# A change to a kernel

A Trainium2 kernel in raw Bass. Each change is traced through the code before it is run; then its result is given, and at the end why.

## The inputs

From the reference program:

~~~python
D_MODEL = 1024
BATCH = 1
SEQ = 256
DEPTH = 1
HEAD_DIM = 64
N_HEADS_TOTAL = D_MODEL // HEAD_DIM
N_HEADS_MOBA = N_HEADS_TOTAL // 2
N_HEADS_SWA = N_HEADS_TOTAL - N_HEADS_MOBA
N_KV_SWA = 2
GQA_GROUP = N_HEADS_SWA // N_KV_SWA
MIX_WIDTH = N_HEADS_TOTAL * HEAD_DIM
MOBA_BLOCK = 256
MOBA_TOPK = 3
MOBA_QCHUNK = 16
SWA_WINDOW = 128
N_BUCKETS = 32
MAX_DISTANCE = 128
D_FF = 4 * D_MODEL
EPS = 1e-6
W_A = N_HEADS_MOBA * HEAD_DIM
W_QB = N_HEADS_SWA * HEAD_DIM
W_KVB = N_KV_SWA * HEAD_DIM
D_IN = 3 * W_A + W_QB + 2 * W_KVB
MLSTM_HEADS = 4
MLSTM_DH = 128
MLSTM_W = MLSTM_HEADS * MLSTM_DH
MLSTM_CHUNK = 128
CONV_W = 5
N_MGATES = 4 * MLSTM_HEADS
DIFF_HEADS = 4
DIFF_DH = 64
DIFF_DV = 2 * DIFF_DH
DIFF_QK_W = DIFF_HEADS * 2 * DIFF_DH
DIFF_W = DIFF_HEADS * DIFF_DV
Q_BLOCK = 128
OFF_MQ = 0
OFF_MK = OFF_MQ + MLSTM_W
OFF_MV = OFF_MK + MLSTM_W
OFF_MO = OFF_MV + MLSTM_W
OFF_MG = OFF_MO + MLSTM_W
OFF_DQ = OFF_MG + N_MGATES
OFF_DK = OFF_DQ + DIFF_QK_W
N_BRANCH = 2
def setup_inputs(seed=0):
    out = dict(first_inputs(seed))
    for name, value in second_inputs(seed + 1).items():
        if name != "x":
            out[name + "_2"] = value
    return out
def setup_inputs(seed=0):
    import zlib
    import numpy as np
    out = dict(_drawn_inputs(seed))
    spreads = {}
    factors = {'sinks': 6.57,
     'b1': 4.704,
     'b2': 8.0,
     'norm_mix_g_2': 6.773,
     'conv_b_2': 8.0,
     'mlstm_norm_g_2': 8.0,
     'diff_lam_2': 5.033,
     'diff_norm_g_2': 8.0,
     'norm_ffn_g_2': 8.0,
     'norm_f_g_2': 5.704}
    for name, (base, spread) in spreads.items():
        noise = np.random.default_rng([zlib.crc32(name.encode()), seed]).standard_normal(out[name].shape)
        drawn = base * np.exp(spread * noise) if base else spread * noise
        out[name] = __import__('jax').numpy.asarray(drawn.astype(out[name].dtype))
    for name, factor in factors.items():
        out[name] = (out[name] * factor).astype(out[name].dtype)
    return out
~~~

## The kernel

This version passes the check below. Parts that the changes do not touch are left out, as marked.

~~~python
from contextlib import ExitStack
import math
import numpy as np
import concourse.bass as bass
from concourse import mybir
ALU = mybir.AluOpType
ACT = mybir.ActivationFunctionType
AX_X = mybir.AxisListType.X
F32 = mybir.dt.float32
BF16 = mybir.dt.bfloat16
F32R = mybir.dt.float32r
P = 128
S = 256
D = 1024
NT = S // P
KD = D // P
HD = 64
# ... lines 18 to 22 left out
MW = 512
# ... lines 24 to 32 left out
SLOT = 2048
RING = 12
N_ADA0, N_WIN, N_ADA12, N_WOUT, N_W1, N_W2, N_MIX2, N_GATES2, N_UP, N_WOUT2 = 8, 9, 16, 4, 16, 16, 14, 8, 4, 4
PRELUDE = N_ADA0 + N_WIN + N_ADA12 + N_WOUT + N_W1 + N_W2 + N_MIX2 + N_GATES2 + N_UP + N_WOUT2
# ... lines 37 to 41 left out
RING_P = 6
MLP_HALF = N_W1 // 2
G_ADA0 = 0
G_WIN = G_ADA0 + N_ADA0
G_ADA12 = G_WIN + N_WIN
G_WOUT = G_ADA12 + N_ADA12
G_MLP = G_WOUT + N_WOUT
G_MIX2 = G_MLP + N_W1 + N_W2
G_GATES2 = G_MIX2 + N_MIX2
G_UP = G_GATES2 + N_GATES2
# ... lines 52 to 58 stand in the diff
    return G_MLP + 2 * MLP_HALF * (i // MLP_HALF) + i % MLP_HALF
def g_w2(i):
    return g_w1(i) + MLP_HALF
C_IDENT = 0
# ... lines 63 to 70 left out
B_CONVW, B_CONVB, B_NMIX, B_NFFN, B_MLN, B_DNG, B_ROWS = 0, 40, 48, 56, 64, 68, 69
# ... lines 72 to 85 left out
    half = BUCKETS // 2
# ... lines 87 to 92 left out
def build_program(nc, A, out, bias_scratch):
    with ExitStack() as ctx:
        def sb(name, shape, dt=F32):
            return ctx.enter_context(nc.sbuf_tensor(name, shape, dt))
        def sems(text):
            return [ctx.enter_context(nc.semaphore(n)) for n in text.split()]
# ... lines 99 to 104 left out
        hR = nc.alloc_sbuf_tensor_at("hR", [P, 2, KD, S], F32R, offset=ring_at + 4 * (RING_P + 4) * SLOT)
        fR = nc.alloc_sbuf_tensor_at("fR", [P, 2, 2 * MLP_HALF, S], F32R, offset=arena_at)
# ... lines 107 to 116 left out
        xres = sb("xres", [P, NT, D])
        xres_at = nc.sbuf_base - 4 * NT * D
        hT = sb("hT", [P, KD, S])
        hT_at = nc.sbuf_base - 4 * KD * S
        ybuf = sb("ybuf", [P, NT, D])
        work = sb("work", [P, NT, D])
        gather_hi = nc.alloc_sbuf_tensor_at("gather_hi", [P, NT, D], F32R, offset=nc.sbuf_base - 8 * NT * D)
        gather_lo = nc.alloc_sbuf_tensor_at("gather_lo", [P, NT, D], F32R, offset=nc.sbuf_base - 4 * NT * D)
        cols = sb("cols", [P, A_ROWS + B_ROWS])
        colA = cols[:, 0:A_ROWS]
        colB = cols[:, A_ROWS:A_ROWS + B_ROWS]
        ones = sb("ones", [P, P])
# ... lines 129 to 135 stand in the diff
        selx = sb("selx", [P, S])
        ccol = sb("ccol", [P, KD])
        cact = sb("cact", [P, KD])
        modcol = sb("modcol", [P, 3, 4, 4])
        fold = sb("fold", [P, 2, KD])
        sinkbc = sb("sinkbc", [P, 8])
# ... lines 142 to 163 left out
        G1 = view(12032, D)
        G2 = view(13056, D)
        b2bc = view(14080, D)
# ... lines 167 to 185 left out
        wg = view(9760, KD, 100)
# ... lines 187 to 197 left out
        best8 = router_s[0:EXPERTS, 64:96].rearrange("p (n m) -> p n m", n=4)
        aff_s = router_s[:, 96:104]
        gfinal = ybuf[:, 0, :]
        expert_rows = nc.alloc_sbuf_tensor_at("expert_rows", [P, 4, 512], F32, offset=xres_at)
# ... lines 202 to 207 stand in the diff
        slot_rounded, slot_split_dve, slot_split_pool = sems("slot_rounded slot_split_dve slot_split_pool")
        (slots_used, ident_in, consts_in, c_in, x_in, rows_in, rows_in_pool, late_in, mg_in, ones_set, cols_turned, cols_set, bias_rows, bias_row_set,
         bias_stored, bias_in, bias_copied, c_acted, crep_set, bg_in, gfinal_in) = sems(
            "slots_used ident_in consts_in c_in x_in rows_in rows_in_pool late_in mg_in ones_set cols_turned cols_set bias_rows bias_row_set "
            "bias_stored bias_in bias_copied c_acted crep_set bg_in gfinal_in")
        modrow_set, mod_turned, modcol_set, folded, g_spread, g_ready = sems(
            "modrow_set mod_turned modcol_set folded g_spread g_ready")
        dve_chain, act_chain, pool_chain = sems("dve_chain act_chain pool_chain")
        win_out = sems("win_out_dve win_out_act")
# ... lines 217 to 224 stand in the diff
            "gate_rows gate_rows_set gate_ln gate_m gate_em gate_cols gate_cols_set pads_set wg_set "
            "bmg_set conv_set qk_set lam_dots lam_exps lam_set")
        (unit_scored, unit_read, unit_arg, unit_exp, unit_comb, unit_turned, unit_T, unit_out, raw_set,
         gates_out) = sems(
            "unit_scored unit_read unit_arg unit_exp unit_comb unit_turned unit_T unit_out raw_set gates_out")
        osig_set, gsig_set, var2_set, root2_set, factors2_set, diff_normed, mixed = sems(
            "osig_set gsig_set var2_set root2_set factors2_set diff_normed mixed")
        (logit16, negmax16, exp16, aff_set, aff_rows, best_set, left_set, taken_set, rank_set, rank_cols, sel_set, sel_rest_set,
         weighted_set, seeded, gathered, xe_out) = sems(
            "logit16 negmax16 exp16 aff_set aff_rows best_set left_set taken_set rank_set rank_cols sel_set sel_rest_set "
            "weighted_set seeded gathered xe_out")
        gather_rounded, gather_split = sems("gather_rounded gather_split")
        pairs_used, selx_turned, selx_ready, silu_set, hid_set, hid_turned, hidT_set, ye_set, scattered_first, scattered = sems(
            "pairs_used selx_turned selx_ready silu_set hid_set hid_turned hidT_set ye_set scattered_first scattered")
        final_set, out_stored = sems("final_set out_stored")
        squared, root_set = sems("squared root_set")
        N1, POST1, N2, POST2, N3, N4, NLAST = range(7)
        normed, turned = sems("normed turned")
        placed = sems("placed_dve placed_act")
        act_rounded, act_split = sems("act_rounded act_split")
        att_rounded, att_split, ff_split = sems("att_rounded att_split ff_split")
        T1, T2, T3, TBRANCH, T4 = range(5)
        TMIXED = 4
        def slot(g):
            return ring[:, g % RING_P, :]
        def arrived(eng, g):
            eng.wait_ge(loaded[g % RING_P], 16 * (g // RING_P + 1))
        def used(g):
            return g + 1
        def pieces(g):
            at = SLOT // 4 if g in BY_POOL else SLOT // 2
# ... lines 256 to 261 left out
        def round_slot(eng, g):
            n = SPLIT.index(g)
            arrived(eng, g)
            if n >= 2:
                eng.wait_ge(slots_used, used(SPLIT[n - 2]))
            for piece in pieces(g):
                nc.scalar.activation(halves(g, 0)[:, piece], slot(g)[:, piece], ACT.Copy).then_inc(slot_rounded, 1)
        def residue_slot(eng, by, g):
            n = SPLIT.index(g)
            sem = slot_split_pool if g in BY_POOL else slot_split_dve
            arrived(eng, g)
            for i, piece in enumerate(pieces(g)):
                eng.wait_ge(slot_rounded, 2 * n + i + 1)
                by.tensor_tensor(halves(g, 1)[:, piece], slot(g)[:, piece], halves(g, 0)[:, piece], ALU.subtract)\
                    .then_inc(sem, 1)
        def after(g, k=2):
            return SPLIT[SPLIT.index(g) + k]
# ... lines 279 to 300 left out
        def k8(g):
            return slot(g).rearrange("p (k n) -> p k n", k=KD)
# ... lines 303 to 313 left out
        for half in range(2):
# ... lines 315 to 322 left out
        for half in range(2):
# ... lines 324 to 330 left out
        def _(sp):
            sp.dma_start(xres[:, :, :], A["x"][0].rearrange("(t p) d -> p t d", p=P)).then_inc(x_in, 16)
            for g, (dst, src) in enumerate(loads):
                if g >= RING_P:
                    if g - RING_P in SPLIT:
                        split_done(sp, g - RING_P)
                    else:
                        sp.wait_ge(slots_used, used(g - RING_P))
                sp.dma_start(dst(g), src).then_inc(loaded[g % RING_P], 16)
            gate_up = [A[n][0].rearrange("e (p h k) n -> e h p (k n)", p=P, h=2) for n in ("w_gate_e_2", "w_up_e_2")]
            down = A["w_down_e_2"][0].rearrange("e (q p c) n -> e q p (c n)", q=4, p=P)
            for u in range(EXPERTS * UNITS_EACH):
                e, kind, b = u // UNITS_EACH, u % UNITS_EACH, u % BUFFERS
                if u == 0:
                    sp.wait_ge(normed, 2 * TBRANCH + 2)
# ... lines 346 to 349 left out
                if u == 3:
                    sp.wait_ge(slots_used, PRELUDE)
# ... lines 352 to 356 left out
                for half, sem in enumerate((unit_loaded[b], second_loaded[b])):
# ... lines 358 to 361 left out
            for t in range(NT):
                for half in range(2):
                    c = slice(512 * half, 512 * (half + 1))
                    sp.wait_ge(final_set, 2 * t + half + 1)
                    sp.dma_start(out[0, t * P:(t + 1) * P, c], work[:, t, c]).then_inc(out_stored, 16)
            sp.wait_ge(out_stored, 16 * 2 * NT)
        @block.tensor
# ... lines 369 to 379 stand in the diff
            def channels_out(o, w, cols, acts, ks):
                for n, (kw, ka) in enumerate(ks):
                    mm = product(o, [x[:, kw, cols] for x in w], [acts[:, part, ka, :] for part in range(2)], "weights",
                                 n == 0, n == len(ks) - 1)
                return mm
            def tokens_out(o, w, cols, t):
                for k in range(KD):
                    mm = product(o, [x[:, k, cols] for x in w], [hR[:, part, k, t * P:(t + 1) * P] for part in range(2)],
                                 "tokens", k == 0, k == KD - 1)
                return mm
            ALL_K = [(k, k) for k in range(KD)]
            def weights_still(g, bank):
                w = parts(g, KD)
# ... lines 393 to 413 stand in the diff
                    mm = nc.tensor.matmul(PS[32 * j:32 * j + 32, bank, :], crep[:, k, :],
                                          slot(g)[:, 512 * j:512 * (j + 1)], start=(k == 0), stop=(k == 7),
                                          tile_position=(0, 32 * j))
                mm.then_inc(slots_used, 1)
            def turn_mod(r, bank):
# ... lines 419 to 430 left out
            turn(PS[:, 0, A_ROWS:A_ROWS + B_ROWS], rowsB[:, :], B_ROWS).then_inc(cols_turned, 1)
            pe.wait_ge(modrow_set, 1)
            turn_mod(0, 3)
            pe.wait_ge(act_split, 2 * T1 + 2)
# ... lines 435 to 470 left out
            def turn_probs(h):
# ... lines 472 to 477 left out
                turn(PS[:, b, S:S + P], probs[:, h % 2, P:S]).then_inc(probs_turned, 1)
# ... lines 479 to 502 left out
            turn_mod(2, 1)
            pe.wait_ge(probsT_set, HEADS)
            for n, (r, j, bank) in enumerate([(1, 0, 2), (1, 1, 3), (2, 2, 6), (2, 3, 7)]):
# ... lines 506 to 539 stand in the diff
                if i in (4, 5, 10, 11, 12, 13):
                    tokens_still(G_MIX2 + i, i % 4)
                else:
                    weights_still(G_MIX2 + i, i % 4)
# ... lines 544 to 658 left out
            for e in range(EXPERTS):
# ... lines 660 to 687 left out
                for q in range(4):
# ... lines 689 to 692 left out
                    for c in range(4):
                        for half in range(2):
                            at = 2 * half + c % 2
# ... lines 696 to 701 left out
                for t in range(NT):
                    for half in range(2):
                        mm = nc.tensor.matmul(PS[:, 4 + 2 * t + half, :], selx[64 * half:64 * half + 64, t * P:(t + 1) * P],
                                              ye[64 * half:64 * half + 64, :], start=False, stop=False,
                                              skip_group_check=True, tile_position=(64 * half, 0))
                    mm.then_inc((scattered_first, scattered)[t], 1)
        @block.vector
        def _(dve):
            V = nc.vector
            then = Chain(dve, dve_chain)
            def factor(n, t):
# ... lines 713 to 738 stand in the diff
            dve.wait_ge(c_acted, 1)
            V.tensor_copy(crep[:, :, :], cact[:, :].unsqueeze(2).to_broadcast([P, KD, 32])).then_inc(crep_set, 1)
            norm(N1)
            dve.wait_ge(cols_turned, 1)
            V.tensor_copy(cols[:, :], PS[:, 0, 0:A_ROWS + B_ROWS]).then_inc(cols_set, 1)
            dve.wait_ge(cols_set, 1)
            def mod_columns(r, bank):
                dve.wait_ge(mod_turned, r + 1)
                V.tensor_tensor(modcol[:, r, :, :], PS[:, bank, :].rearrange("p (q j i) -> p j q i", q=4, j=4)[:, :, :, 0],
                                colA[:, A_BADA + 16 * r:A_BADA + 16 * (r + 1)].rearrange("p (j q) -> p j q", j=4),
                                ALU.add).then_inc(modcol_set, 1)
# ... lines 750 to 755 left out
            dve.wait_ge(slots_used, used(G_ADA0 + 7))
# ... lines 757 to 797 left out
            for h in range(HEADS + 3):
# ... lines 799 to 811 left out
                if 1 <= h <= HEADS:
# ... lines 813 to 821 left out
                    if g == 7:
                        dve.wait_ge(slots_used, used(G_ADA12 + 7))
                        V.tensor_copy(modrow[:, 1, :], PS[:, 6, :]).then_inc(modrow_set, 1)
                if h >= 4 and h % 2 == 0:
                    att_residue(h // 2 - 2)
            dve.wait_ge(slots_used, used(G_ADA12 + 15))
            V.tensor_copy(modrow[:, 2, :], PS[:, 7, :]).then_inc(modrow_set, 1)
# ... lines 829 to 869 stand in the diff
                    if i >= 2:
                        dve.wait_ge(w1_out, i - 1)
                    for m in range(2):
# ... lines 873 to 879 stand in the diff
                                    fR[:, 0, c:c + 2, :].rearrange("p m s -> p (m s)"), ALU.subtract).then_inc(ff_split, 1)
# ... lines 881 to 896 stand in the diff
            dve.wait_ge(pads_set, 2)
            V.tensor_scalar(R[:, 0, :], PS[0:36, 4, 0:S], bmg[0:36, :], None, ALU.add)
            then(V.tensor_scalar(R[:, 1, :], PS[64:100, 4, 0:S], bmg[64:100, :], None, ALU.add))
            V.scalar_tensor_tensor(R[:, 2, :], R[:, 1, :], -1.0, R[:, 1, :], ALU.mult, ALU.min).then_inc(gate_rows_set, 1)
            def gate_scans():
# ... lines 902 to 904 left out
                for part, way in ((0, 1), (32, -1)):
# ... lines 906 to 910 left out
                    V.tensor_tensor(r[:, 7, :], r[:, 3, :], r[:, 5, :], ALU.add).then_inc(gate_m, 1)
# ... lines 912 to 1062 left out
            for half in range(2):
                for br in range(2):
# ... lines 1065 to 1072 left out
                    dst = (hflat[:, 1024 * half:1024 * (half + 1)], work[:, half, :])[br]
# ... lines 1074 to 1154 left out
        def _(act):
            N = nc.scalar
            then = Chain(act, act_chain)
# ... lines 1158 to 1160 left out
            for at, n, name in ((B_CONVB, 8, "conv_b_2"), (B_NMIX, 8, "norm_mix_g_2"),
                                (B_NFFN, 8, "norm_ffn_g_2"), (B_MLN, 4, "mlstm_norm_g_2"), (B_DNG, 1, "diff_norm_g_2")):
                act.dma_start(rowsB[at:at + n, :], A[name][0].rearrange("(c p) -> c p", p=P)).then_inc(rows_in, 16)
            def everywhere(row, n):
                return bass.AP(row.tensor, row.offset, [[0, P], [1, n]])
            def late_loads():
# ... lines 1167 to 1175 left out
                for part, at in ((0, 0), (64, 4), (32, 8), (96, 12)):
                    act.dma_start(bmg[part:part + 4, :], A["b_mgate_2"][0, at:at + 4]
                                  .rearrange("(a b) -> a b", b=1)).then_inc(mg_in, 16)
                act.dma_start(b2bc, everywhere(A["b2"], D)).then_inc(late_in, 16)
                act.dma_start(G1, everywhere(A["norm_gains"][0, 1], D)).then_inc(late_in, 16)
                act.dma_start(G2, everywhere(A["norm_gains"][0, 3], D)).then_inc(late_in, 16)
            def root(n, t, src, junk):
                N.activation(junk[:, t, :], src[:, t, :], ACT.Square, accum_out=stats[:, n, t:t + 1]).then_inc(squared, 1)
# ... lines 1184 to 1189 stand in the diff
                for t in range(NT):
# ... lines 1191 to 1208 stand in the diff
            act.wait_ge(ones_set, 2)
            roots(N1, xres, work)
            act.wait_ge(cols_set, 1)
            act.wait_ge(folded, 1)
            shift1 = modcol[:, 0, 0:2, :].rearrange("p j q -> p (j q)")
            place(T1, 4, hT, lambda k: fold[:, 0, k:k + 1], lambda k: shift1[:, k:k + 1])
# ... lines 1215 to 1217 left out
            for i in range(N_WIN):
# ... lines 1219 to 1222 left out
                act.wait_ge(slots_used, used(G_WIN + i))
# ... lines 1224 to 1234 left out
            act.dma_start(ybuf[:, 0, :], everywhere(bg[2 * D:3 * D], D)).then_inc(bg_in, 16)
            act.dma_start(ybuf[:, 1, :], everywhere(bg[5 * D:6 * D], D)).then_inc(bg_in, 16)
            act.wait_ge(lam_dots, 1)
            N.activation(lam[:, 2:4], lam[:, 0:2], ACT.Exp).then_inc(lam_exps, 1)
            for h in range(HEADS + 2):
# ... lines 1240 to 1249 left out
                if 1 <= h <= HEADS:
# ... lines 1251 to 1254 left out
                    N.activation(probsT[:, g % 2, :].rearrange("p (b s) -> p b s", b=3)[:, :, ::-1],
                                 PS[:, 2 + g % 2, 0:384].rearrange("p (b s) -> p b s", b=3), ACT.Copy)\
                        .then_inc(probsT_set, 1)
                if h >= 2 and h % 2 == 1:
                    pair = (h - 2) // 2
                    act.wait_ge(weighed, 2 * pair + 2)
                    N.activation(hR[:, 0, pair, :], PS[:, 4 + pair % 2, 0:S], ACT.Copy).then_inc(att_rounded, 1)
# ... lines 1262 to 1285 stand in the diff
                    c = 2 * (i % MLP_HALF)
                    N.activation(square[:, i % 2, :], relu[:, i % 2, :], ACT.Square)
                    N.activation(fR[:, 0, c:c + 2, :].rearrange("p m s -> p (m s)"), relu[:, i % 2, :], ACT.Square)\
                        .then_inc(w1_out, 1)
# ... lines 1290 to 1298 stand in the diff
                if i in range(4, 4 + 8):
                    c = i - 4
                    act.wait_ge(conv_set, c + 1)
                    N.activation(qkc[:, c, :], conv[:, c % 2, :], ACT.Silu).then_inc(qk_set, 1)
                if i % 2 == 0:
                    continue
                act.wait_ge(slots_used, used(G_MIX2 + i))
# ... lines 1306 to 1309 left out
                if i < 4:
                    dst, src = zpad[:, 2 * i:2 * i + 2, 2:2 + S], turned_
                elif i == 5:
                    dst, src = vo[:, :, 256:512], tokens_
                elif i < 10:
                    dst, src = dqk[:, 2 * (i - 6):2 * (i - 6) + 2, :], turned_
                elif i == 11:
                    dst, src = dv[:, :, 256:512], tokens_
                else:
                    dst, src = vo[:, :, MW + 256:2 * MW], tokens_
                N.activation(dst, src, ACT.Copy).then_inc(mix_out[1], 1)
                R = rows2[0:36, :, :]
                if i == 1:
                    act.wait_ge(gate_rows_set, 1)
                    then(N.activation(R[:, 2, :], R[:, 2, :], ACT.Exp))
                    N.activation(R[:, 2, :], R[:, 2, :], ACT.Ln, bias=1.0).then_inc(gate_ln, 1)
                if i == 5:
                    act.wait_ge(gate_m, 2)
                    N.activation(R[:, 7, :], R[:, 7, :], ACT.Exp, scale=-1.0).then_inc(gate_em, 1)
            def unit_exps(u):
# ... lines 1330 to 1333 left out
                else:
                    for n in range(4):
                        last = N.activation(E[:, n * S:(n + 1) * S], E[:, n * S:(n + 1) * S], ACT.Exp,
                                            scale=HD ** -0.5, bias=s[:, n:n + 1], accum_out=s[:, 4 + n:5 + n])
# ... lines 1338 to 1391 left out
            for t in range(NT):
                last = N.activation(aff[:, t, :], PS[:, 0, t * EXPERTS:(t + 1) * EXPERTS], ACT.Exp,
                                    bias=aff_s[:, t:t + 1], accum_out=aff_s[:, 2 + t:3 + t])
# ... lines 1395 to 1397 left out
            for e in range(EXPERTS):
# ... lines 1399 to 1406 left out
                N.activation(selx[:, :], PS[:, 0, 0:S], ACT.Copy).then_inc(selx_ready, 1)
                act.wait_ge(pairs_used, 2 * (UNITS_EACH * e + 6))
                N.activation(ye[:, :], PS[:, 3, :], ACT.Copy).then_inc(ye_set, 1)
            expect(ACT.Sqrt)
            for t in range(NT):
                act.wait_ge((scattered_first, scattered)[t], EXPERTS)
                N.activation(ybuf[:, 1, :], PS[:, 4 + 2 * t:6 + 2 * t, :].rearrange("p b n -> p (b n)"), ACT.Square,
                             accum_out=stats[:, NLAST, t:t + 1]).then_inc(squared, 1)
                act.wait_ge(squared, 2 * NLAST + t + 1)
                N.activation(stats[:, NLAST, 2 + t:3 + t], stats[:, NLAST, t:t + 1], ACT.Sqrt, scale=1.0 / D,
                             bias=eps[:, :]).then_inc(root_set, 1)
        @block.gpsimd
        def _(pool):
            G = nc.gpsimd
            then = Chain(pool, pool_chain)
            pool.dma_start(rowsA[A_GAIN:A_GAIN + 32, :], A["norm_gains"][0].rearrange("g (c p) -> (g c) p", p=P))\
                .then_inc(rows_in_pool, 16)
            for at, n, name in ((A_BADA, 48, "b_ada"), (A_B1, 32, "b1")):
                pool.dma_start(rowsA[at:at + n, :], A[name][0].rearrange("(c p) -> c p", p=P)).then_inc(rows_in_pool, 16)
# ... lines 1426 to 1430 left out
            for h in range(HEADS):
                src = bass.AP(bias_scratch.tensor, bias_scratch.offset + h * 384, [[1, P], [1, S]])
                pool.dma_start(biasm[:, h, 0:S], src).then_inc(bias_in, 16)
            pool.wait_ge(bias_in, 16 * HEADS)
            G.tensor_copy(biasm[:, :, S:384], biasm[:, :, P:S]).then_inc(bias_copied, 1)
            pool.wait_ge(x1_set, 1)
            pool.wait_ge(mg_in, 16 * 5)
            then(G.memset(wg, 0.0))
# ... lines 1439 to 1446 stand in the diff
            G.memset(rows2[0:36, :, :], 0.0).then_inc(pads_set, 1)
            for g in BY_POOL[1:]:
                residue_slot(pool, G, g)
# ... lines 1450 to 1457 left out
def kernel(**inputs):
# ... lines 1459 to 1469 left out
    bias_scratch = nc.dram_tensor("bias_scratch", [HEADS, 384], F32, kind="Internal").ap()
# ... lines 1471 to 1473 left out
~~~

## The check

Each version is built for the chip and then run in the instruction-level simulator with its race detector on. The run must end, and the outputs must be finite and agree with the reference within bounds. A version can fail by a data race, a semaphore race, a deadlock, NaN or inf, wrong values, a read of memory that it has not written, or a refusal by the build. The simulator fills memory that was never written with NaN and refuses most reads of bytes that still belong to an earlier tile.

## Change 1, to the kernel above

~~~diff
--- before.py
+++ after.py
@@ -52,7 +52,8 @@
 G_WOUT2 = G_UP + N_UP
 G_EXPERTS = G_WOUT2 + N_WOUT2
 assert G_EXPERTS == PRELUDE
-SPLIT = [g for g in range(PRELUDE) if g >= G_WIN and not G_ADA12 <= g < G_WOUT]
+RAW = (G_MLP,)
+SPLIT = [g for g in range(PRELUDE) if g >= G_WIN and not G_ADA12 <= g < G_WOUT and g not in RAW]
 BY_POOL = [g for g in SPLIT if G_MIX2 <= g < G_UP]
 BY_DVE = [g for g in SPLIT if g not in BY_POOL]
 def g_w1(i):
@@ -129,7 +130,7 @@
         stats = sb("stats", [P, 7, 6])
         eps = sb("eps", [P, 1])
         foreseen = sb("foreseen", [P, 1])
-        wout_sq = sb("wout_sq", [P, NT, N_WOUT])
+        half_sq = sb("half_sq", [P, NT, 4])
         crep = sb("crep", [P, KD, 32])
         lambc = sb("lambc", [P, 4, HD])
         crep_at = nc.sbuf_base - 4 * 2 * 256
@@ -202,6 +203,7 @@
         silu, hid, ye = expert_rows[:, 0, :], expert_rows[:, 1, :], expert_rows[:, 3, :]
         hidT = expert_rows[:, 2, :].rearrange("p (c j t) -> p c j t", c=4, j=4)
         PS = ctx.enter_context(nc.psum_tensor("PS", [P, 8, 512], F32))
+        sums = PS[:, 4:8, :].rearrange("p (t b) n -> p t (b n)", t=NT)
         loaded = [ctx.enter_context(nc.semaphore(f"loaded{i}")) for i in range(RING_P)]
         unit_loaded = [ctx.enter_context(nc.semaphore(f"unit_loaded{i}")) for i in range(BUFFERS)]
         second_loaded = [ctx.enter_context(nc.semaphore(f"second_loaded{i}")) for i in range(BUFFERS)]
@@ -217,8 +219,8 @@
         kswap_in, = sems("kswap_in")
         scored, logit_set, negmax_set, exp_set, probs_set, probs_turned, probsT_set, weighed = sems(
             "scored logit_set negmax_set exp_set probs_set probs_turned probsT_set weighed")
-        wout_squared, w2_gained = sems("wout_squared w2_gained")
-        w1_relu, w1_out, w2_out, x1_set, x2_set, x3_set = sems("w1_relu w1_out w2_out x1_set x2_set x3_set")
+        wout_first, y1_gained = sems("wout_first y1_gained")
+        w1_relu, w1_out, w2_done, half_squared, half_biased, y2_gained, x1_set, x2_set, x3_set = sems("w1_relu w1_out w2_done half_squared half_biased y2_gained x1_set x2_set x3_set")
         mix_out = sems("mix_out_dve mix_out_act")
         (gate_rows, gate_rows_set, gate_ln, gate_m, gate_em, gate_cols, gate_cols_set, pads_set, wg_set,
          bmg_set, conv_set, qk_set, lam_dots, lam_exps, lam_set) = sems(
@@ -369,11 +371,11 @@
         def _(pe):
             def turn(out_, in_, n=P):
                 return nc.tensor.transpose(out_, in_, ident[0:n, 0:n])
-            def product(o, weights, tokens, still, start, stop):
+            def product(o, weights, tokens, still, start, stop, onto=False):
                 first, second = (weights, tokens) if still == "weights" else (tokens, weights)
-                nc.tensor.matmul(o, first[0], second[0], start=start, stop=False)
-                nc.tensor.matmul(o, first[0], second[1], start=False, stop=False)
-                return nc.tensor.matmul(o, first[1], second[0], start=False, stop=stop)
+                nc.tensor.matmul(o, first[0], second[0], start=start, stop=False, skip_group_check=onto)
+                nc.tensor.matmul(o, first[0], second[1], start=False, stop=False, skip_group_check=onto)
+                return nc.tensor.matmul(o, first[1], second[0], start=False, stop=stop, skip_group_check=onto)
             def parts(g, k):
                 split_done(pe, g)
                 return [halves(g, part).rearrange("p (k n) -> p k n", k=k) for part in range(2)]
@@ -393,21 +395,30 @@
                 for m in range(2):
                     mm = channels_out(PS[:, bank, m * S:(m + 1) * S], w, slice(m * P, (m + 1) * P), hR, ALL_K)
                 mm.then_inc(slots_used, 1)
+            def raw_channels(g, bank, t):
+                for m in range(2):
+                    for k in range(KD):
+                        mm = nc.tensor.matmul(PS[:, bank, m * S + t * P:m * S + (t + 1) * P],
+                                              k8(g)[:, k, m * P:(m + 1) * P], hT[:, k, t * P:(t + 1) * P],
+                                              start=(k == 0), stop=(k == KD - 1))
+                return mm
             def tokens_still(g, bank):
                 w = parts(g, KD)
                 for t in range(NT):
                     mm = tokens_out(PS[:, bank, t * 256:(t + 1) * 256], w, slice(0, 256), t)
                 mm.then_inc(slots_used, 1)
+            def turn_tile(n, src, base, t):
+                pe.wait_ge(normed, 2 * n + t + 1)
+                if n == TBRANCH:
+                    pe.wait_ge(diff_normed, t + 1)
+                for k in range(KD):
+                    mm = turn(PS[:, base + 2 * t + k // 4, (k % 4) * P:(k % 4 + 1) * P],
+                              src[:, t, k * P:(k + 1) * P])
+                    if k % 4 == 3:
+                        mm.then_inc(turned, 1)
             def turn_tiles(n, src, base):
                 for t in range(NT):
-                    pe.wait_ge(normed, 2 * n + t + 1)
-                    if n == TBRANCH:
-                        pe.wait_ge(diff_normed, t + 1)
-                    for k in range(KD):
-                        mm = turn(PS[:, base + 2 * t + k // 4, (k % 4) * P:(k % 4 + 1) * P],
-                                  src[:, t, k * P:(k + 1) * P])
-                        if k % 4 == 3:
-                            mm.then_inc(turned, 1)
+                    turn_tile(n, src, base, t)
             def ada(g, k, bank):
                 arrived(pe, g)
                 for j in range(4):
@@ -506,34 +517,71 @@
                 nc.tensor.matmul(PS[:, bank, :], ones[32 * j:32 * j + 1, :], modrow[32 * j:32 * j + 1, r, :],
                                  start=True, stop=True, tile_position=(32 * j, 0)).then_inc(g_spread, 1)
             pe.wait_ge(att_split, HEADS // 2)
+            def wout(i, t):
+                bank = 4 + t if i < 2 else t
+                w = parts(G_WOUT + i, KD)
+                return tokens_out(PS[:, bank, 256 * (i % 2):256 * (i % 2 + 1)], w, slice(0, 256), t)
+            for i in range(2):
+                wout(i, 0)
+                wout(i, 1).then_inc(slots_used, 1)
             pe.wait_ge(modcol_set, 3)
+            wout(2, 0)
+            wout(3, 0).then_inc(wout_first, 1)
+            wout(2, 1).then_inc(slots_used, 1)
+            wout(3, 1).then_inc(slots_used, 1)
+            def seed_b2(t):
+                for c in range(2):
+                    nc.tensor.matmul(PS[:, 4 + 2 * t + c, :], ones[0:1, :], b2bc[0:1, 512 * c:512 * (c + 1)], start=True,
+                                     stop=False, skip_group_check=True)
+            turn_tile(T2, work, 2, 0)
             pe.wait_ge(g_ready, 4)
-            for i in range(N_WOUT):
-                tokens_still(G_WOUT + i, i)
-            turn_tiles(T2, work, 4)
+            seed_b2(1)
+            pe.wait_ge(placed[0], 2 * T2 + 1)
+            pe.wait_ge(placed[1], 2 * T2 + 1)
+            arrived(pe, G_MLP)
+            raw_channels(G_MLP, 0, 0)
+            turn_tile(T2, work, 2, 1)
+            pe.wait_ge(placed[0], 2 * T2 + 2)
+            pe.wait_ge(placed[1], 2 * T2 + 2)
+            raw_channels(G_MLP, 0, 1).then_inc(slots_used, 1)
+            seed_b2(0)
             pe.wait_ge(act_split, 2 * T2 + 2)
+            def mlp_out(i, t, c):
+                pe.wait_ge(ff_split, i + 1)
+                w = parts(g_w2(i), 2)
+                for a in range(2):
+                    mm = product(PS[:, 4 + 2 * t + c, :], [x[:, a, 512 * c:512 * (c + 1)] for x in w],
+                                 [fR[:, part, 2 * (i % MLP_HALF) + a, t * P:(t + 1) * P] for part in range(2)],
+                                 "tokens", False, i == N_W2 - 1 and a == 1, onto=True)
+                return mm
             for half in range(2):
                 these = range(half * MLP_HALF, (half + 1) * MLP_HALF)
                 for i in these:
                     if i >= 4:
                         pe.wait_ge(w1_relu, 2 * (i - 3))
-                    weights_still(g_w1(i), i % 4)
+                    if g_w1(i) not in RAW:
+                        weights_still(g_w1(i), i % 4)
                 for i in these:
-                    pe.wait_ge(ff_split, i + 1)
-                    w = parts(g_w2(i), 2)
-                    for a in range(2):
+                    if i < N_W2 - 2:
                         for t in range(NT):
                             for c in range(2):
-                                mm = product(PS[:, 4 + 2 * t + c, :], [x[:, a, 512 * c:512 * (c + 1)] for x in w],
-                                             [fR[:, part, 2 * (i % MLP_HALF) + a, t * P:(t + 1) * P] for part in range(2)],
-                                             "tokens", i == 0 and a == 0, i == N_W2 - 1 and a == 1)
-                    mm.then_inc(slots_used, 1)
-            turn_tiles(T3, work, 0)
+                                mm = mlp_out(i, t, c)
+                        mm.then_inc(slots_used, 1)
+            for t, c in ((0, 0), (0, 1), (1, 0)):
+                mlp_out(N_W2 - 2, t, c)
+                mlp_out(N_W2 - 1, t, c).then_inc(w2_done, 1)
+            mlp_out(N_W2 - 2, 1, 1).then_inc(slots_used, 1)
+            mlp_out(N_W2 - 1, 1, 1).then_inc(slots_used, 1)
+            for t in range(NT):
+                turn_tile(T3, work, 0, t)
+                pe.wait_ge(wg_set, 4)
+                pe.wait_ge(placed[0], 2 * T3 + t + 1)
+                pe.wait_ge(placed[1], 2 * T3 + t + 1)
+                for k in range(KD):
+                    mm = nc.tensor.matmul(PS[0:100, 4, t * P:(t + 1) * P], wg[:, k, :], hT[:, k, t * P:(t + 1) * P],
+                                          start=(k == 0), stop=(k == KD - 1))
+            mm.then_inc(gate_rows, 1)
             pe.wait_ge(act_split, 2 * T3 + 2)
-            pe.wait_ge(wg_set, 4)
-            for k in range(KD):
-                mm = nc.tensor.matmul(PS[0:100, 4, 0:S], wg[:, k, :], hT[:, k, :], start=(k == 0), stop=(k == KD - 1))
-            mm.then_inc(gate_rows, 1)
             for i in range(N_MIX2):
                 if i >= 4:
                     pe.wait_ge(mix_out[i % 2], (i - 4) // 2 + 1)
@@ -713,26 +761,30 @@
                 dve.wait_ge(root_set, 2 * n + t + 1)
                 then(V.reciprocal(stats[:, n, 4 + t:5 + t], stats[:, n, 2 + t:3 + t]))
                 return stats[:, n, 4 + t:5 + t]
-            def norm(n):
+            def norm_tile(n, t, src=xres):
+                V.tensor_scalar(work[:, t, :], src[:, t, :], factor(n, t), None, ALU.mult).then_inc(normed, 1)
+            def norm(n, src=xres):
                 for t in range(NT):
-                    V.tensor_scalar(work[:, t, :], xres[:, t, :], factor(n, t), None, ALU.mult).then_inc(normed, 1)
+                    norm_tile(n, t, src)
+            def place_tile(n, base, dst, scale, shift, t):
+                dve.wait_ge(turned, 4 * n + 2 * t + 1)
+                for k in range(4):
+                    o, i = dst[:, k, t * P:(t + 1) * P], PS[:, base + 2 * t, k * P:(k + 1) * P]
+                    if shift is None:
+                        last = V.tensor_scalar(o, i, scale(k), None, ALU.mult)
+                    else:
+                        last = V.tensor_scalar(o, i, scale(k), shift(k), ALU.mult, ALU.add)
+                last.then_inc(placed[0], 1)
             def place(n, base, dst, scale, shift):
-                for j in (0, 2):
-                    dve.wait_ge(turned, 4 * n + j + 1)
-                    for q in range(4):
-                        k = 4 * (j % 2) + q
-                        o, i = dst[:, k, (j // 2) * P:(j // 2 + 1) * P], PS[:, base + j, q * P:(q + 1) * P]
-                        if shift is None:
-                            last = V.tensor_scalar(o, i, scale(k), None, ALU.mult)
-                        else:
-                            last = V.tensor_scalar(o, i, scale(k), shift(k), ALU.mult, ALU.add)
-                    last.then_inc(placed[0], 1)
+                for t in range(NT):
+                    place_tile(n, base, dst, scale, shift, t)
+            def residue_tile(n, src, t):
+                tile = slice(t * P, (t + 1) * P)
+                dve.wait_ge(act_rounded, 2 * n + t + 1)
+                V.tensor_tensor(hR[:, 1, :, tile], src[:, :, tile], hR[:, 0, :, tile], ALU.subtract).then_inc(act_split, 1)
             def residue_act(n, src):
                 for t in range(NT):
-                    tile = slice(t * P, (t + 1) * P)
-                    dve.wait_ge(act_rounded, 2 * n + t + 1)
-                    V.tensor_tensor(hR[:, 1, :, tile], src[:, :, tile], hR[:, 0, :, tile], ALU.subtract)\
-                        .then_inc(act_split, 1)
+                    residue_tile(n, src, t)
             V.memset(ones[:, :], 1.0).then_inc(ones_set, 1)
             V.memset(eps[:, :], EPS).then_inc(ones_set, 1)
             V.memset(bmg[:, :], 0.0).then_inc(bmg_set, 1)
@@ -829,41 +881,47 @@
             dve.wait_ge(lam_exps, 1)
             then(V.tensor_tensor(lam[:, 4:5], lam[:, 3:4], lam[:, 2:3], ALU.subtract))
             V.tensor_scalar(lam[:, 5:6], lam[:, 4:5], -LAM_INIT, None, ALU.add).then_inc(lam_set, 1)
+            for i in range(2):
+                residue_slot(dve, V, G_WOUT + i)
             mod_columns(1, 0)
             mod_columns(2, 1)
             fold_gain(1, 2, modcol[:, 2, 0:2, :].rearrange("p j q -> p (j q)"))
             dve.wait_ge(bg_in, 16 * 2)
-            for n, bank in enumerate((2, 3, 6, 7)):
+            def spread_gain(n, bank):
                 half = slice(512 * (n % 2), 512 * (n % 2) + 512)
                 G, bg = (G1, G2)[n // 2], ybuf[:, n // 2, half]
                 dve.wait_ge(g_spread, n + 1)
                 then(V.tensor_tensor(bg, PS[:, bank, :], bg, ALU.add))
                 V.tensor_tensor(G[:, half], G[:, half], bg, ALU.mult).then_inc(g_ready, 1)
+            for n, bank in enumerate((2, 3)):
+                spread_gain(n, bank)
+            residue_slot(dve, V, G_WOUT + 2)
+            for n, bank in enumerate((6, 7)):
+                spread_gain(2 + n, bank)
             dve.wait_ge(g_ready, 4)
-            for g in range(G_WOUT, G_WOUT + 2):
-                residue_slot(dve, V, g)
-            def add_normed(n, src, done):
-                for t in range(NT):
-                    if n == POST2 and t == 1:
-                        dve.wait_ge(w2_gained, 1)
-                    V.scalar_tensor_tensor(xres[:, t, :], src[:, t, :], factor(n, t), xres[:, t, :], ALU.mult, ALU.add)\
-                        .then_inc(done, 1)
-            for i in range(N_WOUT):
-                if i < 3:
-                    residue_slot(dve, V, after(G_WOUT + i))
-                dve.wait_ge(wout_squared, i + 1)
-                if i == N_WOUT - 1:
-                    V.tensor_reduce(stats[:, POST1, 0:2], wout_sq[:, :, :], AX_X, ALU.add).then_inc(squared, 2)
-                c = slice(256 * i, 256 * (i + 1))
-                last = V.tensor_tensor(ybuf[:, :, c], PS[:, i, :].rearrange("p (t n) -> p t n", t=NT),
-                                       G1[:, c].unsqueeze(1).to_broadcast([P, NT, 256]), ALU.mult)
-            then(last)
-            add_normed(POST1, ybuf, x1_set)
-            norm(N2)
+            residue_slot(dve, V, G_WOUT + 3)
+            first = slice(0, 512)
+            dve.wait_ge(half_squared, 2)
+            V.tensor_tensor(ybuf[:, :, first], PS[:, 4:6, :], G1[:, first].unsqueeze(1).to_broadcast([P, NT, 512]), ALU.mult)\
+                .then_inc(y1_gained, 1)
+            def first_sum(t):
+                dve.wait_ge(squared, 2 * POST1 + t + 1)
+                V.tensor_tensor(ybuf[:, t, 512:D], PS[:, t, :], G1[:, 512:D], ALU.mult).then_inc(y1_gained, 1)
+                r = factor(POST1, t)
+                dve.wait_ge(y1_gained, t + 2)
+                V.scalar_tensor_tensor(xres[:, t, :], ybuf[:, t, :], r, xres[:, t, :], ALU.mult, ALU.add).then_inc(x1_set, 1)
             shift2 = modcol[:, 1, 2:4, :].rearrange("p j q -> p (j q)")
-            place(T2, 4, hT, lambda k: fold[:, 1, k:k + 1], lambda k: shift2[:, k:k + 1])
-            residue_act(T2, hT)
+            t2_place = lambda t: place_tile(T2, 2, hT, lambda k: fold[:, 1, k:k + 1], lambda k: shift2[:, k:k + 1], t)
+            first_sum(0)
+            norm_tile(N2, 0)
+            first_sum(1)
+            t2_place(0)
+            norm_tile(N2, 1)
+            residue_tile(T2, hT, 0)
             residue_slot(dve, V, G_MLP + 1)
+            t2_place(1)
+            residue_tile(T2, hT, 1)
+            residue_slot(dve, V, G_MLP + 2)
             for half in range(2):
                 for i in range(half * MLP_HALF, (half + 1) * MLP_HALF):
                     dve.wait_ge(slots_used, used(g_w1(i)))
@@ -873,7 +931,8 @@
                         c = 2 * i + m
                         V.tensor_scalar(relu[:, i % 2, m * S:(m + 1) * S], PS[:, i % 4, m * S:(m + 1) * S],
                                         colA[:, A_B1 + c:A_B1 + c + 1], 0.0, ALU.add, ALU.max).then_inc(w1_relu, 1)
-                    residue_slot(dve, V, after(g_w1(i)))
+                    if g_w1(i) not in RAW:
+                        residue_slot(dve, V, after(g_w1(i)))
                     dve.wait_ge(w1_out, i + 1)
                     c = 2 * (i % MLP_HALF)
                     V.tensor_tensor(fR[:, 1, c:c + 2, :].rearrange("p m s -> p (m s)"), square[:, i % 2, :],
@@ -881,16 +940,26 @@
                 for i in range(half * MLP_HALF, (half + 1) * MLP_HALF):
                     if g_w2(i) < G_MIX2 - 2:
                         residue_slot(dve, V, after(g_w2(i)))
-            dve.wait_ge(slots_used, used(G_MIX2 - 1))
-            for t in range(NT):
-                V.tensor_tensor(ybuf[:, t, :], PS[:, 4 + 2 * t:6 + 2 * t, :].rearrange("p b n -> p (b n)"), b2bc, ALU.add)\
-                    .then_inc(w2_out, 1)
-            dve.wait_ge(w2_out, 1)
-            then(V.tensor_tensor(work[:, 0, :], ybuf[:, 0, :], G2, ALU.mult))
-            add_normed(POST2, work, x2_set)
-            norm(N3)
-            place(T3, 0, hT, lambda k: colB[:, B_NMIX + k:B_NMIX + k + 1], None)
-            residue_act(T3, hT)
+            mix_gain = lambda k: colB[:, B_NMIX + k:B_NMIX + k + 1]
+            def second_sum(t):
+                for c in range(2):
+                    half = slice(512 * c, 512 * (c + 1))
+                    if c == 0:
+                        dve.wait_ge(half_squared, NT + t + 1)
+                    else:
+                        dve.wait_ge(squared, 2 * POST2 + t + 1)
+                    V.tensor_tensor(work[:, t, half], PS[:, 4 + 2 * t + c, :], G2[:, half], ALU.mult).then_inc(y2_gained, 1)
+                r = factor(POST2, t)
+                dve.wait_ge(y2_gained, 2 * t + 2)
+                V.scalar_tensor_tensor(xres[:, t, :], work[:, t, :], r, xres[:, t, :], ALU.mult, ALU.add).then_inc(x2_set, 1)
+            second_sum(0)
+            norm_tile(N3, 0)
+            second_sum(1)
+            place_tile(T3, 0, hT, mix_gain, None, 0)
+            norm_tile(N3, 1)
+            residue_tile(T3, hT, 0)
+            place_tile(T3, 0, hT, mix_gain, None, 1)
+            residue_tile(T3, hT, 1)
             R = rows2[0:36, :, :]
             dve.wait_ge(gate_rows, 1)
             dve.wait_ge(mg_in, 16 * 5)
@@ -1184,6 +1253,19 @@
                 act.wait_ge(squared, 2 * n + t + 1)
                 N.activation(stats[:, n, 2 + t:3 + t], stats[:, n, t:t + 1], ACT.Sqrt, scale=1.0 / D, bias=eps[:, :])\
                     .then_inc(root_set, 1)
+            def half_square(n, t, src):
+                at = 2 * (n == POST2)
+                N.activation((work if n == POST1 else ybuf)[:, t, 0:512], src, ACT.Square, accum_out=half_sq[:, t, at:at + 1]).then_inc(half_squared, 1)
+                act.wait_ge(half_squared, at + t + 1)
+                N.activation(half_sq[:, t, at + 1:at + 2], half_sq[:, t, at:at + 1], ACT.Identity, scale=1.0 / D,
+                             bias=eps[:, :]).then_inc(half_biased, 1)
+            def root_rest(n, t, src):
+                at = 2 * (n == POST2)
+                N.activation((work if n == POST1 else ybuf)[:, t, 512:D], src, ACT.Square, accum_out=stats[:, n, t:t + 1]).then_inc(squared, 1)
+                act.wait_ge(half_biased, at + t + 1)
+                act.wait_ge(squared, 2 * n + t + 1)
+                N.activation(stats[:, n, 2 + t:3 + t], stats[:, n, t:t + 1], ACT.Sqrt, scale=1.0 / D,
+                             bias=half_sq[:, t, at + 1:at + 2]).then_inc(root_set, 1)
             def expect(function):
                 N.activation(foreseen[:, :], eps[:, :], function)
             def roots(n, src, junk, ready=None):
@@ -1191,18 +1273,23 @@
                     if ready:
                         act.wait_ge(ready, t + 1)
                     root(n, t, src, junk)
+            def place_tile(n, base, dst, scale, shift, t):
+                tile = slice(t * P, (t + 1) * P)
+                act.wait_ge(turned, 4 * n + 2 * t + 2)
+                for k in range(4, KD):
+                    last = N.activation(dst[:, k, tile], PS[:, base + 2 * t + 1, (k - 4) * P:(k - 3) * P], ACT.Identity,
+                                        scale=scale(k), bias=(0.0 if shift is None else shift(k)))
+                last.then_inc(placed[1], 1)
+            def round_tile(n, dst, t):
+                tile = slice(t * P, (t + 1) * P)
+                act.wait_ge(placed[0], 2 * n + t + 1)
+                act.wait_ge(placed[1], 2 * n + t + 1)
+                N.activation(hR[:, 0, :, tile], dst[:, :, tile], ACT.Copy).then_inc(act_rounded, 1)
             def place(n, base, dst, scale, shift, split=True):
                 for t in range(NT):
-                    tile = slice(t * P, (t + 1) * P)
-                    act.wait_ge(turned, 4 * n + 2 * t + 2)
-                    for k in range(4, KD):
-                        last = N.activation(dst[:, k, tile], PS[:, base + 2 * t + 1, (k - 4) * P:(k - 3) * P], ACT.Identity,
-                                            scale=scale(k), bias=(0.0 if shift is None else shift(k)))
-                    last.then_inc(placed[1], 1)
+                    place_tile(n, base, dst, scale, shift, t)
                     if split:
-                        act.wait_ge(placed[0], 2 * n + t + 1)
-                        act.wait_ge(placed[1], 2 * n + t + 1)
-                        N.activation(hR[:, 0, :, tile], dst[:, :, tile], ACT.Copy).then_inc(act_rounded, 1)
+                        round_tile(n, dst, t)
             act.wait_ge(c_in, 16)
             N.activation(cact[:, :], ccol[:, :], ACT.Silu).then_inc(c_acted, 1)
             act.wait_ge(x_in, 16)
@@ -1262,24 +1349,31 @@
             for g in range(G_WOUT, G_WOUT + 2):
                 round_slot(act, g)
             expect(ACT.Sqrt)
-            for i in range(N_WOUT):
-                if i < 3:
-                    round_slot(act, after(G_WOUT + i))
-                act.wait_ge(slots_used, used(G_WOUT + i))
-                for t in range(NT):
-                    last = N.activation(work[:, t, 256 * i:256 * (i + 1)], PS[:, i, t * 256:(t + 1) * 256], ACT.Square,
-                                        accum_out=wout_sq[:, t, i:i + 1])
-                last.then_inc(wout_squared, 1)
-            act.wait_ge(squared, 2 * POST1 + 2)
-            N.activation(stats[:, POST1, 2:4], stats[:, POST1, 0:2], ACT.Sqrt, scale=1.0 / D, bias=eps[:, :])\
-                .then_inc(root_set, 2)
-            roots(N2, xres, ybuf, x1_set)
+            for i in range(2, N_WOUT):
+                round_slot(act, G_WOUT + i)
+            act.wait_ge(slots_used, used(G_WOUT + 1))
+            for t in range(NT):
+                half_square(POST1, t, PS[:, 4 + t, :])
+            act.wait_ge(wout_first, 1)
+            root_rest(POST1, 0, PS[:, 0, :])
+            act.wait_ge(x1_set, 1)
+            root(N2, 0, xres, ybuf)
+            act.wait_ge(slots_used, used(G_WOUT + 3))
+            root_rest(POST1, 1, PS[:, 1, :])
             shift2 = modcol[:, 1, 2:4, :].rearrange("p j q -> p (j q)")
-            place(T2, 4, hT, lambda k: fold[:, 1, k:k + 1], lambda k: shift2[:, k:k + 1])
+            t2_place = lambda t: place_tile(T2, 2, hT, lambda k: fold[:, 1, k:k + 1], lambda k: shift2[:, k:k + 1], t)
+            t2_place(0)
+            act.wait_ge(x1_set, 2)
+            root(N2, 1, xres, ybuf)
+            round_tile(T2, hT, 0)
             round_slot(act, G_MLP + 1)
+            t2_place(1)
+            round_tile(T2, hT, 1)
+            round_slot(act, G_MLP + 2)
             for half in range(2):
                 for i in range(half * MLP_HALF, (half + 1) * MLP_HALF):
-                    round_slot(act, after(g_w1(i)))
+                    if g_w1(i) not in RAW:
+                        round_slot(act, after(g_w1(i)))
                     act.wait_ge(w1_relu, 2 * i + 2)
                     if i >= 2:
                         act.wait_ge(ff_split, i - 1)
@@ -1290,9 +1384,23 @@
                 for i in range(half * MLP_HALF, (half + 1) * MLP_HALF):
                     if g_w2(i) < G_MIX2 - 1:
                         round_slot(act, after(g_w2(i)))
-            roots(POST2, ybuf, hT[:, :, :].rearrange("p (t k) s -> p t (k s)", t=NT), w2_out)
-            roots(N3, xres, ybuf, x2_set)
-            place(T3, 0, hT, lambda k: colB[:, B_NMIX + k:B_NMIX + k + 1], None)
+            mix_gain = lambda k: colB[:, B_NMIX + k:B_NMIX + k + 1]
+            act.wait_ge(w2_done, 1)
+            half_square(POST2, 0, PS[:, 4, :])
+            act.wait_ge(w2_done, 2)
+            root_rest(POST2, 0, PS[:, 5, :])
+            act.wait_ge(x2_set, 1)
+            root(N3, 0, xres, ybuf)
+            act.wait_ge(w2_done, 3)
+            half_square(POST2, 1, PS[:, 6, :])
+            act.wait_ge(slots_used, used(G_MIX2 - 1))
+            root_rest(POST2, 1, PS[:, 7, :])
+            place_tile(T3, 0, hT, mix_gain, None, 0)
+            act.wait_ge(x2_set, 2)
+            root(N3, 1, xres, ybuf)
+            round_tile(T3, hT, 0)
+            place_tile(T3, 0, hT, mix_gain, None, 1)
+            round_tile(T3, hT, 1)
             round_slot(act, G_MIX2 + 1)
             for i in range(N_MIX2):
                 round_slot(act, G_MIX2 + i + 2)
@@ -1439,8 +1547,6 @@
             for at, row in ((0, 0), (4, 64), (8, 32), (12, 96)):
                 G.tensor_copy(wg[:, :, row:row + 4], mgate[:, :, at:at + 4]).then_inc(wg_set, 1)
             residue_slot(pool, G, BY_POOL[0])
-            pool.wait_ge(w2_out, 2)
-            G.tensor_tensor(work[:, 1, :], ybuf[:, 1, :], G2, ALU.mult).then_inc(w2_gained, 1)
             pool.wait_ge(x2_set, 2)
             G.memset(zpad[:, :, 0:2], 0.0)
             G.memset(zpad[:, :, S + 2:S + 4], 0.0).then_inc(pads_set, 1)
~~~

### Trace

1. The diff, in order.
 - `RAW = (G_MLP,)` leaves slot 37 out of `SPLIT`.
 - `wout_sq` [P,2,4] becomes `half_sq` [P,2,4]; `sums` is a PSUM view.
 - Semaphores: `wout_squared`, `w2_gained` and `w2_out` go. `wout_first`, `y1_gained`, `w2_done`, `half_squared`, `half_biased` and `y2_gained` come.
 - PE helpers: `product` gains `onto`; `raw_channels` and `turn_tile` are new.
 - PE main: w_out goes to banks 4, 5 (first halves) and 0, 1 (second halves). T2 turns go to banks 2 to 5, b2 is seeded into banks 4 to 7, the last two w2 slots are reordered, and the gate rows are done by tile.
 - DVE: `norm_tile`, `place_tile` and `residue_tile` appear; both residual sums become per-tile (`first_sum`, `second_sum`).
 - ACT: `half_square` and `root_rest` split each sum of squares in two; `root` calls are interleaved by tile.
 - Pool: the gain multiply of tile 1 goes, with its wait on `w2_out`.

2. Slot numbers. G_WIN=8, G_ADA12=17, G_WOUT=33, G_MLP=37, G_MIX2=69. `SPLIT` holds 8..16 (n=0..8), 33..36 (n=9..12), then 38 (n=13). Is the counter `slots_used` still raised in slot order? PE raises it for w_out 0 and 1 (34, 35), then at `wout(2, 1)` and `wout(3, 1)` (36, 37), then at `raw_channels(G_MLP, 0, 1)` (38). The load of slot 43 waits `slots_used` >= 38 because 37 is not in `SPLIT`. The order agrees with `used(g)`.

3. Can the w_out stage start? ACT rounds slots 33 and 34, then 35, which waits `used(SPLIT[9])` = 34. DVE runs `residue_slot` for 33 and 34 before `mod_columns`, so PE can run `wout(0, ...)` and reach 34. Slot 36 waits 35, which `wout(1, 1)` gives. PE then waits `modcol_set` 3, which DVE gives after those residues. DVE's residue of 35 follows gains 0 and 1, whose `g_spread` matmuls PE issued earlier. No cycle here.

4. Banks of w_out. Do banks 4 and 5 still hold attention products? PE waits `att_split` 8, which follows the last rounding and residue of those banks. Banks 0 and 1 held the turned modulation rows, read by `mod_columns`; `pe.wait_ge(modcol_set, 3)` stands before `wout(2, 0)`. That closes both.

5. Banks 2 and 3 receive `turn_tile(T2, work, 2, 0)` before PE waits `g_ready` 4. It waits `normed` >= 2*1+0+1 = 3. DVE issues that third `norm_tile` after all four `spread_gain` calls, with `dve.wait_ge(g_ready, 4)` between, so the reads of banks 2 and 3 have finished.

6. First halves of the new y1 on ACT. `half_square(POST1, t, PS[:, 4 + t, :])` raises `half_squared` to 1 and 2, each followed by a wait for its own value (at=0: 1, 2) before the Identity reads the accumulator. DVE reads banks 4 and 5 only after `half_squared` 2, so the two engines do not meet on a bank, which the Trainium skill's PSUM page says raises a collision error.

7. Now the count of `squared`. It is the semaphore behind every square on ACT. `root` raises it by 1, then has `act.wait_ge(squared, 2 * n + t + 1)` before its Sqrt; `root_rest` does the same. The constants are N1=0, POST1=1, N2=2. Does the count still reach each target now that tiles of POST1 and N2 alternate?
 - `roots(N1, ...)`: raises to 1, waits 1; raises to 2, waits 2.
 - `root_rest(POST1, 0, ...)`: raises to 3, waits 2*1+0+1 = 3. Met.
 - `root(N2, 0, xres, ybuf)`: raises to 4, waits 2*2+0+1 = 5. Not met by its own increment.
 - `root_rest(POST1, 1, ...)`: would raise to 5, but it stands later in ACT's stream, behind that wait.

8. Could another engine give the fifth increment? The former DVE `V.tensor_reduce(stats[:, POST1, 0:2], ...).then_inc(squared, 2)` is removed, and no other new DVE, PE or Pool line raises `squared`. In the old order the count was N1 2, POST1 4 by that reduce, N2 5 and 6, so the targets were exact and no hidden extra increment before N2 fits that numbering. In the new order ACT stops at `root(N2, 0)` with `squared` at 4 and a target of 5.

9. What do the others do then? `first_sum(0)` on DVE waits `squared` 3, multiplies bank 0 by G1, and its `factor(POST1, 0)` waits `root_set` 3: the two of N1 plus `root_rest(POST1, 0)`. That is met, so `x1_set` becomes 1 and ACT does enter `root(N2, 0)`. DVE next runs `norm_tile(N2, 0)`, whose `factor` waits `root_set` >= 5, while `root_set` stands at 3. So DVE stops too. PE waits in `turn_tile(T2, work, 2, 0)` for `normed` 3, which is at 2. SP runs out of freed slots. Nobody can advance ACT.

10. Is any loose count met before that stop? `first_sum(1)` would wait `squared` 4 and `root_set` 4, targets that N2's tile 0 could meet, but DVE stops before it. The accesses up to the stop are ordered: `ybuf[:, 0, :]` is overwritten as ACT's junk only after `x1_set` 1, when DVE has read it; `work` is free of T1 by then.

11. The same interleaving appears at POST2 and N3: before `root(N3, 0)` the count by these increments would be 7 after `root_rest(POST2, 0)` and 8 after its own, against 2*4+0+1 = 9. It repeats the stop, later.

12. The remaining new pieces, briefly. `raw_channels` takes fp32 `hT` and fp32 ring weights into bank 0, its groups one after another, so a `start` clearing the bank's bits cuts no open group. `seed_b2` writes whole banks with `start=True` on one row of `ones` and `b2bc`, so later `start=False` products add to it. Whether `late_in` for b2bc is awaited before `g_ready` stands in lines left out. `half_sq` has the shape that `wout_sq` had, so space does not grow. No operand looks illegal at build.

13. Weighing. The stop at `root(N2, 0)` is certain on every schedule, because ACT waits for an increment that only its own later instruction gives. No earlier race or refusal was found. The forecast is a hang, with ACT at `squared` >= 5 and DVE and PE behind it.

Verdict before the run: it deadlocks (chance of passing: 3 in 100).

### Result

The version deadlocked.

~~~text
DeadlockException: Deadlock detected!
simulate(): machine quiescent with 36 timeline(s) still parked — deadlock:
  core 0 I-146: parked on SemWait { wait: SyncWait { sync_type: semaphore, id: 119, ant_name: Some("slots_used"), wait_mode: sem_ge_imm, wait_value: Some(38), wait_reg: None }, receive_overhead_ns: 0 }
  core 0 I-1543: parked on SemWait { wait: SyncWait { sync_type: semaphore, id: 237, ant_name: Some("normed"), wait_mode: sem_ge_imm, wait_value: Some(3), wait_reg: None }, receive_overhead_ns: 29 }
  core 0 I-7070: parked on SemWait { wait: SyncWait { sync_type: semaphore, id: 236, ant_name: Some("root_set"), wait_mode: sem_ge_imm, wait_value: Some(5), wait_reg: None }, receive_overhead_ns: 7 }
[cut]
~~~

## Trying a fix

Steps 7 to 11 found it. `root_set` 5 is DVE's `factor(N2, 0)`, `normed` 3 is PE's `turn_tile(T2, work, 2, 0)`, and `slots_used` 38 is SP's load of slot 43. The message is cut before ACT's line. POST1/N2 and POST2/N3 need counts in interleaved order, on both engines.

~~~diff
--- before.py
+++ after.py
@@ -248,4 +248,10 @@
         T1, T2, T3, TBRANCH, T4 = range(5)
         TMIXED = 4
+        def root_count(n, t):
+            if n in (POST1, POST2):
+                return 2 * n + 2 * t + 1
+            if n in (N2, N3):
+                return 2 * n + 2 * t
+            return 2 * n + t + 1
         def slot(g):
             return ring[:, g % RING_P, :]
@@ -759,5 +765,5 @@
             then = Chain(dve, dve_chain)
             def factor(n, t):
-                dve.wait_ge(root_set, 2 * n + t + 1)
+                dve.wait_ge(root_set, root_count(n, t))
                 then(V.reciprocal(stats[:, n, 4 + t:5 + t], stats[:, n, 2 + t:3 + t]))
                 return stats[:, n, 4 + t:5 + t]
@@ -906,5 +912,5 @@
                 .then_inc(y1_gained, 1)
             def first_sum(t):
-                dve.wait_ge(squared, 2 * POST1 + t + 1)
+                dve.wait_ge(squared, root_count(POST1, t))
                 V.tensor_tensor(ybuf[:, t, 512:D], PS[:, t, :], G1[:, 512:D], ALU.mult).then_inc(y1_gained, 1)
                 r = factor(POST1, t)
@@ -948,5 +954,5 @@
                         dve.wait_ge(half_squared, NT + t + 1)
                     else:
-                        dve.wait_ge(squared, 2 * POST2 + t + 1)
+                        dve.wait_ge(squared, root_count(POST2, t))
                     V.tensor_tensor(work[:, t, half], PS[:, 4 + 2 * t + c, :], G2[:, half], ALU.mult).then_inc(y2_gained, 1)
                 r = factor(POST2, t)
@@ -1251,5 +1257,5 @@
             def root(n, t, src, junk):
                 N.activation(junk[:, t, :], src[:, t, :], ACT.Square, accum_out=stats[:, n, t:t + 1]).then_inc(squared, 1)
-                act.wait_ge(squared, 2 * n + t + 1)
+                act.wait_ge(squared, root_count(n, t))
                 N.activation(stats[:, n, 2 + t:3 + t], stats[:, n, t:t + 1], ACT.Sqrt, scale=1.0 / D, bias=eps[:, :])\
                     .then_inc(root_set, 1)
@@ -1264,5 +1270,5 @@
                 N.activation((work if n == POST1 else ybuf)[:, t, 512:D], src, ACT.Square, accum_out=stats[:, n, t:t + 1]).then_inc(squared, 1)
                 act.wait_ge(half_biased, at + t + 1)
-                act.wait_ge(squared, 2 * n + t + 1)
+                act.wait_ge(squared, root_count(n, t))
                 N.activation(stats[:, n, 2 + t:3 + t], stats[:, n, t:t + 1], ACT.Sqrt, scale=1.0 / D,
                              bias=half_sq[:, t, at + 1:at + 2]).then_inc(root_set, 1)
~~~

The targets become POST1 3 and 5, N2 4 and 6, POST2 7 and 9, N3 8 and 10, which is the order in which ACT raises `squared` and `root_set`. N1, N4 and NLAST keep theirs. The counts of `normed`, `turned`, `placed` and `half_squared` also fit. What remains is a fault beyond the old stop, such as the wait for `b2bc` or an overlap of buffers in left-out lines. Chance of passing: 82 in 100.

The patched version passed the check.

The patched version passed, which confirms the recounted targets and that neither `b2bc` nor an overlap of buffers in left-out lines fails in the simulator; it was not run on a chip. The patch cures the fault. It changes only wait values, so the interleaving by tile stays and nothing is given up. No hunk was tested alone; the printed lines show no further place to mend.

## Why change 1 failed

The deciding rule comes from the code: where each event raises a counting semaphore by one, in order, a target waits for an event and those before it, and for nothing later, only if it equals that event's place in the order of the increments. `2 * n + t + 1` holds that place only while both tiles of one stage come before the next stage. Before the change they did: DVE's reduce raised `squared` by two for POST1, and `roots` took both tiles of N1, N2, POST2 and N3 in turn.

A chip would hang too (not run): the Trainium skill's page on debugging hangs names unsatisfiable semaphore waits as a cause.

The trace in hindsight. The forecast was right, and by the true cause. Step 7 decided it, with `squared` at 4 against 5, and step 9 foresaw where DVE, PE and SP stop. One clause is false, though the count does not rest on it: step 7 calls `squared` the semaphore behind every square on ACT, but the squares of `half_square` raise `half_squared`, and those of the MLP are signalled by `w1_out`.

Step 11's second stop, 8 against 9, recounts correctly: N1, POST1 and N2 give 6, POST2 tile 0 gives 7, N3 tile 0 gives 8. The patched version lacks it, since `root_count(N3, 0)` is 8.

Step 12 left the arrival of `b2bc` to left-out lines. The failing run stopped before `seed_b2`, so only the run of the patched version, which keeps those lines, speaks for it, and in the simulator alone.

To carry over. When a change interleaves stages that share one counting semaphore, recount every target that is computed from a stage number against the new issue order, on the raising engine and on each waiting one.
